# A change to a kernel

A Trainium2 kernel in raw Bass. Each change is traced through the code before it is run; then its result is given, and at the end why.

## The inputs

From the reference program:

~~~python
D_MODEL = 1024
BATCH = 1
SEQ = 256
DEPTH = 2
CHUNK = 64
SB_BLOCK = 128
EPS = 1e-6
GLA_HEADS = 4
GLA_HEAD_K = 64
GLA_HEAD_V = 128
GLA_DK = GLA_HEADS * GLA_HEAD_K
GLA_DV = GLA_HEADS * GLA_HEAD_V
GLA_GATE_RANK = 16
GLA_GATE_NORMALIZER = 16.0
SB_HEADS = 8
SB_HEAD_DIM = 64
SB_D = SB_HEADS * SB_HEAD_DIM
MIX_WIDTH = GLA_DV + SB_D
IN_WIDTH = 2 * GLA_DK + 2 * GLA_DV + GLA_GATE_RANK + 3 * SB_D
CONV_WIDTH = 31
D_FF = -(-8 * D_MODEL // (3 * 256)) * 256
N_EVEN = (DEPTH + 1) // 2
N_ODD = DEPTH // 2
DEPTH_2 = 1
RET_HEADS = 4
RET_QK_DIM = 256
RET_V_DIM = 256
RET_QK = RET_HEADS * RET_QK_DIM
RET_V = RET_HEADS * RET_V_DIM
POOL_WINDOWS = (2, 4, 8, 16)
POOL_GROUPS = 4
POOL_GROUP_DIM = 256
POOL_WIDTH = POOL_GROUPS * POOL_GROUP_DIM
N_BRANCH = 2
IN_WIDTH_2 = 2 * RET_QK + 2 * RET_V + POOL_WIDTH + N_BRANCH * D_MODEL
D_FF_2 = 2816
ROPE_BASE = 10000.0
NORM_EPS = 1e-6
FFN_RES_WEIGHT = 0.5
_drawn_inputs = setup_inputs
def setup_inputs(seed=0):
    out = dict(first_inputs(seed))
    for name, value in second_inputs(seed + 1).items():
        if name != "x":
            out[name + "_2"] = value
    return out
def setup_inputs(seed=0):
    import zlib
    import numpy as np
    out = dict(_drawn_inputs(seed))
    spreads = {}
    factors = {'hy_sb_q_norm': 4.607,
     'hy_sb_k_norm': 5.044,
     'cv_b_pw1': 5.343,
     'cv_ln_b': 5.667,
     'cv_b_pw2': 3.514,
     'norm_ffn1_2': 8.0,
     'norm_mix_2': 5.706,
     'gate_bias_2': 8.0,
     'pool_scale_2': 25.351,
     'norm_ffn2_2': 29.088,
     'norm_final_2': 8.269}
    for name, (base, spread) in spreads.items():
        noise = np.random.default_rng([zlib.crc32(name.encode()), seed]).standard_normal(out[name].shape)
        drawn = base * np.exp(spread * noise) if base else spread * noise
        out[name] = __import__('jax').numpy.asarray(drawn.astype(out[name].dtype))
    for name, factor in factors.items():
        out[name] = (out[name] * factor).astype(out[name].dtype)
    return out
~~~

## The kernel

This version passes the check below. Parts that the changes do not touch are left out, as marked.

~~~python
from contextlib import ExitStack
import concourse.bass as bass
from concourse import mybir
P = 128
D = 1024
T = 256
FC = 11
FAST = 8
UC = 2048
R = 4
S = 4
PIECES = {0: 4, 1: 2, 2: 2}
# ... lines 13 to 41 left out
    def up(self, name, *key, by=1):
        n = self.made[name] = self.made.get(name, 0) + by
        if key:
            assert self.counting or self.value[name, key] == n
            self.value[name, key] = n
        return self.sem(name), by
    def at(self, name, *key):
        name, key = self.same.get((name, key), (name, key))
        if self.counting:
            return self.sem(name), self.value.get((name, key), 1)
        return self.sem(name), self.value[name, key]
# ... lines 53 to 56 left out
class Banks:
    def __init__(self, signals):
        self.s, self.of, self.before = signals, {}, {}
# ... lines 60 to 62 left out
    def take(self, b, *key):
        self.of[key], self.before[key] = b, self.uses[b]
        self.uses[b] += 1
        return b
# ... lines 67 to 69 left out
    def room(self, *key):
        return self.s.sem(f"empty{self.of[key]}"), self.before[key]
    def full(self, *key):
        return self.s.up(f"full{self.of[key]}", *key)
    def filled(self, *key):
        return self.s.at(f"full{self.of[key]}", *key)
    def empty(self, *key):
        name = f"empty{self.of[key]}"
        self.s.value[name, key] = self.before[key] + 1
        return self.s.sem(name), 1
    def emptied(self, *key):
        return self.s.at(f"empty{self.of[key]}", *key)
class Waits:
    def __init__(self, engine):
        self.engine, self.met = engine, {}
    def wait_ge(self, sem, value):
        if self.met.get(sem.name, 0) < value:
            self.met[sem.name] = value
            self.engine.wait_ge(sem, value)
# ... lines 89 to 93 left out
def build(nc, xin, wst, wg, wg2, cst, par, brow, cosin, rmask, pmat, dft, w_dw, b_dw, out):
# ... lines 95 to 97 left out
    with ExitStack() as ctx:
        def sb(name, shape, dt=F32):
            return ctx.enter_context(nc.sbuf_tensor(name, shape, dt))
        sig = Signals(nc, ctx)
        banks = Banks(sig)
        raw = sb("raw", [P, R, UC])
        whi = sb("whi", [P, S, UC], F32R)
        wlo = sb("wlo", [P, S, UC], F32R)
        xh = sb("xh", [P, 8, T], F32R)
        xl = sb("xl", [P, 8, T], F32R)
        yh = sb("yh", [P, 8, T], F32R)
        yl = sb("yl", [P, 8, T], F32R)
# ... lines 110 to 120 left out
        ps = [ctx.enter_context(nc.psum_tensor(f"ps{i}", [P, 512], F32)) for i in range(8)]
# ... lines 122 to 150 left out
        def tcols(t):
            return slice(P * t, P * t + P)
# ... lines 153 to 155 left out
        U, n = {}, 0
# ... lines 157 to 186 left out
        def raw_free(n):
            return lo_at(users[n][-1])
        def lo_at(v):
            return sig.at("lo", v)
        def hi(e, q, v):
            if v < NU:
                q.wait_ge(*raw_ready(v))
                if v >= S:
                    q.wait_ge(*sig.at("used", v - S))
                e.copy(whi[:, v % S, :], raw_at(v)).then_inc(*sig.up("hi", v))
        def lo(e, q, v):
            if v < NU:
                q.wait_ge(*sig.at("hi", v))
                if v >= S:
                    q.wait_ge(*sig.at("used", v - S))
                e.scalar_tensor_tensor(out=wlo[:, v % S, :], in0=raw_at(v), scalar=1.0,
                                       in1=whi[:, v % S, :].bitcast(F32), op0=ALU.mult,
                                       op1=ALU.subtract).then_inc(*sig.up("lo", v))
        def piece(v, n, k):
            return v, slice(UC // n * k, UC // n * (k + 1))
        def hi_piece(e, q, v, n, k):
            q.wait_ge(*sig.at(f"raw{v}_{k}", v, k))
            s, cols = piece(v, n, k)
            e.copy(whi[:, s, cols], raw[:, s, cols]).then_inc(*sig.up("hi_piece", v, k))
        def lo_piece(e, q, v, n, k):
            s, cols = piece(v, n, k)
            q.wait_ge(*sig.at("hi_piece", v, k))
            e.tensor_tensor(wlo[:, s, cols], raw[:, s, cols], whi[:, s, cols].bitcast(F32),
# ... lines 215 to 217 left out
        def lo_quarter(e, q, v, k, ready="hi"):
            q.wait_ge(*sig.at(ready, v))
            if v >= S:
                q.wait_ge(*sig.at("used", v - S))
            cols = slice(UC // 4 * k, UC // 4 * k + UC // 4)
            e.scalar_tensor_tensor(out=wlo[:, v % S, cols], in0=raw_at(v)[:, cols], scalar=1.0,
                                   in1=whi[:, v % S, cols].bitcast(F32), op0=ALU.mult,
                                   op1=ALU.subtract).then_inc(*sig.up("lo", v) if k == 3 else sig.up("lo_quarter", v, k))
        def hi_half(e, q, v, k):
# ... lines 227 to 229 left out
            if v >= S:
                q.wait_ge(*sig.at("used", v - S))
            cols = slice(UC // 2 * k, UC // 2 * k + UC // 2)
            e.copy(whi[:, v % S, cols], raw_at(v)[:, cols]).then_inc(*sig.up("hi", v) if k else sig.up("hi_half", v))
# ... lines 234 to 237 left out
        def mm(e, o, a, b, start=True, stop=True, skip=False):
            return e.matmul(o, a, b, start=start, stop=stop, skip_group_check=skip)
        def tr(e, o, i):
            return e.transpose(o, i, ident[0:i.shape[0], 0:i.shape[0]])
        def h_at(stage, t, half):
            if stage is None:
                return sig.at(f"x{t}{half}", 0)
            if stage == "bp2":
                return sig.at("h_bias", t, half)
            return banks.emptied("acc", stage, t, half)
        def turn_x(e, q, name, after, t, half, src=None, to="x", ready=None):
            b = banks.take_turn(to, name, t, half)
            q.wait_ge(*banks.room(to, name, t, half))
            q.wait_ge(*(ready or h_at(after, t, half)))
            src = h[:, t, :] if src is None else src
            for i in range(4):
                k = 4 * half + i
                last = tr(e, ps[b][:, 128 * i:128 * i + 128], src[:, 128 * k:128 * k + 128])
            last.then_inc(*banks.full(to, name, t, half))
        def quarter(e, q, key, u, t, j, b, lh, ll, ready):
            if j == 0:
                banks.take(b, key, t)
                q.wait_ge(*banks.room(key, t))
            q.wait_ge(*ready(t, j))
            for k in range(4):
                q.wait_ge(*(sig.at("lo_piece", u + j, k // 2) if u + j in PIECES else lo_at(u + j)))
                kk = 4 * j + k
                s = (u + j) % S
                last = mm3(e, ps[b][:, :], lh[:, kk, tcols(t)], ll[:, kk, tcols(t)], whi[:, s, 512 * k:512 * k + 512],
                           wlo[:, s, 512 * k:512 * k + 512], kk == 0, kk == 7)
            if j == 1:
                last.then_inc(*banks.full(key, t))
                if t == 1:
                    sig.alias("used", (u + 1,), f"full{b}", (key, t))
            elif t == 1:
                last.then_inc(*sig.up("used", u))
        def x_of(name):
            return lambda t, j: banks.emptied("x", name, t, j)
        def chunk(e, q, key, u, ready, bank=(4, 5), lh=xh, ll=xl):
# ... lines 277 to 283 stand in the diff
                    banks.take(acc[half], "acc", stage, t, half)
                    q.wait_ge(*banks.room("acc", stage, t, half))
# ... lines 286 to 300 stand in the diff
                              whi[:, u % S, c], wlo[:, u % S, c], first and k == 0, last and k == 1)
                    if (last and stage == "n2") and t == 1 and k == 1 and half == 0:
                        end.then_inc(*banks.full("acc", stage, t, 0))
            if last:
                end.then_inc(*banks.full("acc", stage, t, 1))
                if t == 1:
                    sig.alias("used", (u,), f"full{acc[1]}", ("acc", stage, t, 1))
            elif t == 1:
                end.then_inc(*sig.up("used", u))
        ACC = ((0, 1), (2, 3))
        def xh_at(name, t, half):
            return sig.at("first_high", 0) if (name, t, half) == ("mix0", 0, 0) else sig.at("xh", name, t, half)
        def norm_act(e, q, name, after, t, x_free=None):
# ... lines 314 to 316 left out
        def norm_half_act(e, q, name, t, half, x_free=None):
            q.wait_ge(*banks.filled("x", name, t, half))
            if name == "nm":
# ... lines 320 to 330 left out
                e.copy(xh[:, 4 * half:4 * half + 4, tcols(t)],
# ... lines 332 to 336 left out
            for i in range(4):
                k = 4 * half + i
                last = e.activation(xh[:, k, tcols(t)], ps[b][:, 128 * i:128 * i + 128], ACT.Copy, bias=0.0,
# ... lines 340 to 348 left out
        def norm_half_dve(e, q, name, t, half):
            q.wait_ge(*xh_at(name, t, half))
            if name == "nm":
                at = (slice(None), slice(4 * half, 4 * half + 4), tcols(t))
# ... lines 353 to 356 left out
            for i in range(4):
                k = 4 * half + i
                last = e.scalar_tensor_tensor(out=xl[:, k, tcols(t)], in0=ps[b][:, 128 * i:128 * i + 128],
                                              scalar=parm(name, k), in1=xh[:, k, tcols(t)].bitcast(F32), op0=ALU.mult,
# ... lines 361 to 375 left out
        def residual(e, q, stage, before, t, acc, combined=None):
            q.wait_ge(*banks.filled("acc", stage, t, 1))
            for half in range(2):
                cols = slice(512 * half, 512 * half + 512)
                q.wait_ge(*(sig.at("combined", combined, t, half) if combined else h_at(before, t, half)))
                e.tensor_tensor(h[:, t, cols], ps[acc[half]][:, :], h[:, t, cols], ALU.add).then_inc(*banks.empty("acc", stage, t, half))
        def split_turned_act(e, q, to, name, t, half, dh, gain=None, y_free=None):
# ... lines 383 to 386 left out
            if gain is None:
                a = e.activation(dh[:, 4 * half:4 * half + 4, tcols(t)],
                                 ps[b][:, :].rearrange("p (k c) -> p k c", k=4), ACT.Copy, bias=0.0, scale=1.0)
            else:
                for i in range(4):
                    a = e.activation(dh[:, 4 * half + i, tcols(t)], ps[b][:, 128 * i:128 * i + 128], ACT.Copy, bias=0.0,
                                     scale=gain)
            a.then_inc(*sig.up("turned_hi", to, name, t, half))
        def split_turned_dve(e, q, to, name, t, half, dh, dl, gain=None):
            q.wait_ge(*sig.at("turned_hi", to, name, t, half))
            b = banks.of[to, name, t, half]
            if gain is None:
                at = (slice(None), slice(4 * half, 4 * half + 4), tcols(t))
                d = e.tensor_tensor(dl[at], ps[b][:, :].rearrange("p (k c) -> p k c", k=4), dh[at].bitcast(F32),
                                    ALU.subtract)
            else:
                for i in range(4):
                    at = (slice(None), 4 * half + i, tcols(t))
# ... lines 405 to 407 left out
        FF = {"ffn0": ("ff0", 1.0, "hy", "mix1", "mix0"), "ffn1": ("ff1", 1.0, "cv", "n1", "mix1"),
# ... lines 409 to 422 left out
        def tensor_hidden(e, q, f, j):
            b = banks.take(7 if 0 < j <= FAST else 6, "hid", f, j)
            q.wait_ge(*banks.room("hid", f, j))
# ... lines 426 to 429 left out
            last.then_inc(*banks.full("hid", f, j))
        def tensor_fast(e, q, f, u, j, products):
            s = u % S
            b11, t1, b21, b22 = (slice(512 * k, 512 * k + 512) for k in range(4))
            for p in products:
# ... lines 435 to 437 left out
                if j == 0:
                    banks.take(b, "fast", f, p)
                    q.wait_ge(*banks.room("fast", f, p))
                q.wait_ge(*lo_at(u))
# ... lines 442 to 448 left out
                if j == FAST - 1:
                    last.then_inc(*banks.full("fast", f, p))
# ... lines 451 to 454 left out
        def tensor_ffn(e, q, f):
            units, weight, before, following, _ = FF[f]
# ... lines 457 to 507 left out
        def scalar_hidden(e, q, f, j):
            q.wait_ge(*banks.filled("hid", f, j))
            q.wait_ge(*sig.at("used", ff_down(U[FF[f][0]], FAST - 2 if j < FAST + 2 else FAST - 1)))
            k0 = 2 * (j % 4)
            e.activation(yh[:, k0:k0 + 2, :], halves(banks.of["hid", f, j]), ACT.Copy, bias=0.0,
                         scale=1.0).then_inc(*sig.up("yh", f, j))
        def scalar_turned(e, q, f, j):
# ... lines 515 to 524 left out
            if j >= 2:
                q.wait_ge(*sig.at("used", ff_down(U[FF[f][0]], j - 2)))
# ... lines 527 to 532 left out
        def scalar_mixed(e, q, f, j):
            v = ff_down(U[FF[f][0]], j)
            q.wait_ge(*sig.at("mixed", v, 3))
            q.wait_ge(*(sig.at("used", ff_down(U[FF[f][0]], j - 1)) if j else sig.at("y_free", FF[f][4])))
            e.copy(mixh, mix).then_inc(*sig.up("mixed_hi", v))
        def scalar_ffn(e, q, f):
            units, weight, before, following, _ = FF[f]
# ... lines 540 to 608 left out
        def vector_hidden(e, q, f, j):
            k0 = 2 * (j % 4)
# ... lines 611 to 647 left out
        def vector_combine(e, q, f, steps):
# ... lines 649 to 652 left out
            def part(t, half):
# ... lines 654 to 696 left out
        def vector_ffn(e, q, f):
            units, weight, before, following, _ = FF[f]
# ... lines 699 to 805 left out
        def tensor_heads(e, q, name, t):
            b = banks.take_turn("turned", name, t)
            q.wait_ge(*banks.room("turned", name, t))
# ... lines 809 to 811 left out
            last.then_inc(*banks.full("turned", name, t))
# ... lines 813 to 848 left out
        def tensor_gate_rank(e, q):
            b = banks.take_turn("glT")
            q.wait_ge(*banks.room("glT"))
# ... lines 852 to 862 left out
            last.then_inc(*banks.full("glT"))
# ... lines 864 to 867 left out
        def tensor_gate_log(e, q):
            b = banks.take_turn("gate_log")
            q.wait_ge(*banks.room("gate_log"))
# ... lines 871 to 874 left out
            last.then_inc(*banks.full("gate_log"))
# ... lines 876 to 897 left out
        def tensor_decays(e, q):
            b = banks.take_turn("rest")
            q.wait_ge(*banks.room("rest"))
# ... lines 901 to 903 left out
            last.then_inc(*banks.full("rest"))
            b = banks.take_turn("decay")
            q.wait_ge(*banks.room("decay"))
# ... lines 907 to 910 left out
            last.then_inc(*banks.full("decay"))
# ... lines 912 to 920 left out
        def tensor_z_scores(e, q, pair):
            heads = (2 * pair, 2 * pair + 1)
            for i in heads:
                banks.take(i % 2, "z", i)
                q.wait_ge(*banks.room("z", i))
# ... lines 926 to 928 left out
            for s0, t0 in ((0, 0), (128, 128)):
                for i in heads:
                    rows = slice(64 * (i % 2), 64 * (i % 2) + 64)
                    last = mm(e, ps[i % 2][:, t0 + s0:t0 + s0 + 256 - t0], skT[rows, pair, s0:s0 + 128], sqT[rows, pair, t0:256])
                    if s0:
                        last.then_inc(*banks.full("z", i))
# ... lines 935 to 969 left out
        def tensor_z_between(e, q, i):
            bt = ps[i % 2]
            banks.take(i % 2, "between", i)
            q.wait_ge(*banks.room("between", i))
# ... lines 974 to 979 left out
            last.then_inc(*banks.full("between", i))
# ... lines 981 to 992 left out
        def tensor_z_values(e, q, pair):
            heads = (2 * pair, 2 * pair + 1)
            bk, c0 = 2 + pair // 2, 256 * (pair % 2)
            if pair % 2 == 0:
                banks.take(bk, "sb", pair // 2)
                q.wait_ge(*banks.room("sb", pair // 2))
# ... lines 999 to 1007 left out
            last.then_inc(*(banks.full("sb", pair // 2) if pair % 2 else sig.up("z_read", pair)))
# ... lines 1009 to 1017 left out
        def tensor_turn_q(e, q):
            b = banks.take_turn("gqT")
            q.wait_ge(*banks.room("gqT"))
# ... lines 1021 to 1026 left out
            last.then_inc(*banks.full("gqT"))
# ... lines 1028 to 1037 left out
        def tensor_state(e, q, t):
            bank = [banks.take_turn("update", 2 * t + c) for c in range(2)]
            for c in range(2):
                q.wait_ge(*banks.room("update", 2 * t + c))
            q.wait_ge(*sig.at("keys", 0))
            q.wait_ge(*banks.emptied("gv", t))
            for j in range(2):
                for c in range(2):
# ... lines 1046 to 1048 left out
                    if j:
                        last.then_inc(*banks.full("update", 2 * t + c))
# ... lines 1051 to 1072 left out
        def tensor_queried(e, q, t):
            b = banks.take_turn("queried", t)
            q.wait_ge(*banks.room("queried", t))
# ... lines 1076 to 1082 left out
            last.then_inc(*banks.full("queried", t))
# ... lines 1084 to 1125 left out
        def tensor_hybrid(e, q):
# ... lines 1127 to 1132 left out
            for t in range(2):
                banks.take(2 + t, "sq", t)
                q.wait_ge(*banks.room("sq", t))
# ... lines 1136 to 1158 left out
            for t in range(2):
                tensor_high(e, q, t, 1, (2, 3))
                tensor_high_rest(e, q, t, 1, (2, 3))
                tensor_low(e, q, t, 1, (0, 1, 2, 3)).then_inc(*banks.full("sq", t))
# ... lines 1163 to 1453 left out
        xn = ar(6144, 2, 1024)
# ... lines 1455 to 1461 left out
        bn, mv = st[:, 32:80].rearrange("p (t c) -> p t c", t=2), st[:, 80:84]
# ... lines 1463 to 1492 left out
        def tensor_prepare(e, q, m):
            q.wait_ge(*sig.at("wk_lo", 0))
            q.wait_ge(*sig.at("ek_lo", 0))
            for half in range(2):
                b = banks.take(2 + half, "spec", m, half)
                q.wait_ge(*banks.room("spec", m, half))
                f0, n = MS[m]
                mm(e, ps[b][0:n, :], ek[0:96, f0:f0 + n],
                   wk[0:96, 512 * half:512 * half + 512]).then_inc(*banks.full("spec", m, half))
# ... lines 1502 to 1540 left out
        def tensor_forward(e, q, c):
            at, n = CH[c]
            for t in range(2):
                for j in range(at // 256, (at + n) // 256):
                    q.wait_ge(*sig.at("u_lo", j, t))
                for m in range(3):
                    b, c0, group = freq_at(c, m)
                    first = m == 0 or freq_at(c, m - 1)[2] != group
                    if t == 0 and first:
                        banks.take(b, "freq", c, group)
                        q.wait_ge(*banks.room("freq", c, group))
# ... lines 1552 to 1555 left out
                    if t == 1 and (m == 2 or freq_at(c, m + 1)[2] != group):
                        last.then_inc(*banks.full("freq", c, group))
        def tensor_last_forward(e, q, t, ms):
# ... lines 1559 to 1561 left out
            for m in ms:
                b, c0, group = freq_at(2, m)
                first = m == 0 or freq_at(2, m - 1)[2] != group
                if t == 0 and first:
                    banks.take(b, "freq", 2, group)
                    q.wait_ge(*banks.room("freq", 2, group))
                    q.wait_ge(*sig.at("fl", 0))
                f0, w = MS[m]
                mm(e, ps[b][0:w, c0:c0 + n], fh[:, t, f0:f0 + w], uh[:, t, at_], t == 0 and first, False, skip=True)
                mm(e, ps[b][0:w, c0:c0 + n], fl[:, t, f0:f0 + w], uh[:, t, at_], False, False, skip=True)
            q.wait_ge(*sig.at("u_lo", 3, t))
            for m in ms:
                b, c0, group = freq_at(2, m)
                f0, w = MS[m]
                last = mm(e, ps[b][0:w, c0:c0 + n], fh[:, t, f0:f0 + w], ul[:, t, at_], False, t == 1, skip=True)
            if t == 1:
                last.then_inc(*banks.full("freq", 2, group))
        def product_parts(c):
            at, n = CH[c]
            (bc, cc, _), (bs, cs_, _) = (freq_at(c, m) for m in range(2))
            return ((prod[:, k, 0:n] for k in (0, 1, 2)), (spec[:, k, at:at + n] for k in range(2)),
                    (ps[bc][:, cc:cc + n], ps[bs][:, cs_:cs_ + n]))
        def vector_real(e, q, c):
            (re, other, _), (kr, ki), (fr, fi) = product_parts(c)
# ... lines 1586 to 1599 left out
        def vector_imag_first(e, q, c):
            (_, _, im), (_, ki), (fr, _) = product_parts(c)
# ... lines 1602 to 1606 left out
        def vector_imag(e, q, c):
            (_, other, im), (kr, _), (_, fi) = product_parts(c)
# ... lines 1609 to 1625 left out
        def freq_part(c, m):
            at, n = CH[c]
            src = (prod[:, 0, 0:n], prod[:, 2, 0:n], spec[0:65, 2, at:at + n])[m]
            rows = slice(0, KS[m])
# ... lines 1630 to 1634 left out
        def scalar_freq(e, q, c, parts=(0, 1, 2)):
            for m in parts:
                hi_, _, src = freq_part(c, m)
# ... lines 1638 to 1644 left out
        def vector_freq(e, q, c, parts=(0, 1, 2)):
            for m in parts:
# ... lines 1647 to 1649 left out
        def conv_bank(t, c):
            return 6 + t if c == 2 else 2 * t + c
        def tensor_inverse(e, q, c, t):
            at, n = CH[c]
            b = banks.take(conv_bank(t, c), "conv", t, c)
            q.wait_ge(*banks.room("conv", t, c))
            for m in range(3):
                q.wait_ge(*sig.at("freq_lo", c, m))
                h_, l_, _ = freq_part(c, m)
                rows = slice(0, KS[m])
                last = mm3(e, ps[b][:, 0:n], gh[rows, m, tcols(t)], gl[rows, m, tcols(t)], h_, l_, m == 0, m == 2)
            last.then_inc(*banks.full("conv", t, c))
        def vector_stats(e, q, t, part):
            c = max(0, part - 1)
            b, c0 = conv_bank(t, c), 256 if part == 1 else 0
            q.wait_ge(*banks.filled("conv", t, c))
            e.bn_stats(bn[:, t, 6 * part:6 * part + 6], ps[b][:, c0:c0 + 256]).then_inc(*sig.up("bn", t, part))
        def vector_moments(e, q, t):
            for part in range(4):
                q.wait_ge(*sig.at("bn", t, part))
            e.bn_aggr(mv[:, 2 * t:2 * t + 2], bn[:, t, :]).then_inc(*sig.up("v"))
            q.wait_ge(*sig.last("v"))
            e.tensor_scalar(mv[:, 2 * t + 1:2 * t + 2], mv[:, 2 * t + 1:2 * t + 2], EPS, None,
                            ALU.add).then_inc(*sig.up("ln_var", t))
        def vector_shift(e, q, t):
            q.wait_ge(*sig.at("ln_rstd", t))
            e.scalar_tensor_tensor(out=st[:, 88 + t:89 + t], in0=mv[:, 2 * t:2 * t + 1], scalar=-1.0,
                                   in1=mv[:, 2 * t + 1:2 * t + 2], op0=ALU.mult, op1=ALU.mult).then_inc(*sig.up("ln_shift", t))
# ... lines 1678 to 1684 stand in the diff
            q.wait_ge(*sig.at("ln_shift", t))
            q.wait_ge(*sig.at("freq_lo", 2, 1))
            for part in range(4):
                q.wait_ge(*sig.at("bn", t, part))
            e.activation(xn[:, t, at:at + n], ps[conv_bank(t, c)][:, 0:n], ACT.Identity, bias=st[:, 88 + t:89 + t],
                         scale=mv[:, 2 * t + 1:2 * t + 2]).then_inc(*banks.empty("conv", t, c))
        def tensor_normed(e, q, t, half):
# ... lines 1692 to 1707 stand in the diff
                    q.wait_ge(*banks.filled("freq", 2, g))
# ... lines 1709 to 1715 stand in the diff
                d.then_inc(*sig.up("first_act", 0))
                return
            for k in (c - 1, c):
                d = e.activation(act[:, k, tcols(t)], ps[b][:, P * (k % 4):P * (k % 4) + P], ACT.Silu,
                                 scale=parm("ln_g", k), bias=parm("ln_b", k))
            if c % 4 == 3:
                d.then_inc(*banks.empty("normed", t, half))
                q.wait_ge(*banks.emptied("normed", t, half))
            else:
                d.then_inc(*sig.up("a"))
                q.wait_ge(*sig.last("a"))
            for g in range(2):
                q.wait_ge(*banks.filled("freq", 2, g))
            e.copy(yh[w], act[w]).then_inc(*sig.up("act_hi", t, c))
        def vector_remainder(e, q, t, c):
            w = (slice(None), slice(c - 1, c + 1), tcols(t))
            q.wait_ge(*sig.at("act_hi", t, c))
            if (t, c) == (0, 1):
                q.wait_ge(*sig.at("first_act", 0))
            e.tensor_tensor(yl[w], act[w], yh[w].bitcast(F32), ALU.subtract).then_inc(*sig.up("act_lo", t, c))
        def tensor_conv(e, q):
            x = x_of("mix1")
            for j in range(4):
                u = U["pw1"] + 2 * j
                for t in range(2):
                    banks.take(4 + t, "pw1", j, t)
                    for i in range(2):
                        if i == 0:
                            q.wait_ge(*banks.room("pw1", j, t))
                        q.wait_ge(*x(t, i))
                        q.wait_ge(*lo_at(u + i))
                        s = (u + i) % S
                        for k in range(4):
                            kk = 4 * i + k
                            last = mm3(e, ps[4 + t][:, :], xh[:, kk, tcols(t)], xl[:, kk, tcols(t)],
                                       whi[:, s, 512 * k:512 * k + 512], wlo[:, s, 512 * k:512 * k + 512], kk == 0, kk == 7)
                        if i == 1:
                            last.then_inc(*banks.full("pw1", j, t))
# ... lines 1754 to 1763 left out
            q.wait_ge(*sig.at("gl", 0))
            tensor_inverse(e, q, 0, 0)
            tensor_last_forward(e, q, 1, (0, 1))
            tensor_last_forward(e, q, 0, (2,))
            tensor_last_forward(e, q, 1, (2,))
            tensor_inverse(e, q, 0, 1)
            tensor_inverse(e, q, 1, 0)
            tensor_inverse(e, q, 2, 0)
# ... lines 1772 to 1783 stand in the diff
            out_part(e, q, "cv", u + 1, 1, 2, yh, yl, ACC[1])
            q.wait_ge(*sig.at("act_lo", 0, 5))
            out_part(e, q, "cv", u + 2, 0, 4, yh, yl, ACC[0])
            q.wait_ge(*sig.at("act_lo", 0, 7))
            out_part(e, q, "cv", u + 3, 0, 6, yh, yl, ACC[0], last=True)
            q.wait_ge(*sig.at("act_lo", 1, 5))
            out_part(e, q, "cv", u + 2, 1, 4, yh, yl, ACC[1])
            for half in range(2):
                turn_x(e, q, "ffn1", "cv", 0, half)
            q.wait_ge(*sig.at("act_lo", 1, 7))
            out_part(e, q, "cv", u + 3, 1, 6, yh, yl, ACC[1], last=True)
            sig.alias("y_free", ("mix1",), "full3", ("acc", "cv", 1, 1))
        def scalar_conv(e, q):
            u = U["pw1"]
# ... lines 1798 to 1803 left out
                    scalar_glu(e, q, j, 1)
                elif j == 2:
                    scalar_glu(e, q, 2, 1)
                    scalar_freq(e, q, 0)
                else:
                    scalar_freq(e, q, 1, (0, 1))
                    scalar_glu(e, q, 3, 1)
                    scalar_freq(e, q, 1, (2,))
                hi(e, q, u + 2 * j + 5)
# ... lines 1813 to 1823 stand in the diff
            hi(e, q, u + 5)
            norm_act(e, q, "ffn1", "cv", 0, sig.at("x_free", "mix1"))
            hi(e, q, u + 6)
        def vector_conv(e, q):
            u = U["pw1"]
            norm_dve(e, q, "mix1", 1)
            lo(e, q, u + 3)
            for j in range(2):
                vector_glu_sum(e, q, j, 0)
                if j:
                    vector_glu_low(e, q, j - 1, 1)
                vector_glu_product(e, q, j, 0)
                if j:
                    lo(e, q, u + 2 * j + 3)
                vector_glu_sum(e, q, j, 1)
                vector_glu_low(e, q, j, 0)
                vector_glu_product(e, q, j, 1)
                lo(e, q, u + 2 * j + 4)
            vector_glu_sum(e, q, 2, 0)
# ... lines 1843 to 1848 stand in the diff
            vector_products(e, q, 0)
# ... lines 1850 to 1856 stand in the diff
            vector_imag_first(e, q, 1)
            vector_imag(e, q, 1)
            vector_glu_sum(e, q, 3, 1)
            vector_third(e, q, 1)
            vector_glu_product(e, q, 3, 1)
            vector_freq(e, q, 1, (0, 1))
            vector_glu_low(e, q, 3, 1)
            vector_freq(e, q, 1, (2,))
            vector_stats(e, q, 0, 0)
            vector_products(e, q, 2)
            vector_freq(e, q, 2)
            for part in range(1, 4):
                vector_stats(e, q, 0, part)
            vector_moments(e, q, 0)
            vector_stats(e, q, 1, 0)
            vector_stats(e, q, 1, 1)
            vector_shift(e, q, 0)
            vector_normed(e, q)
# ... lines 1875 to 1889 stand in the diff
            vector_remainder(e, q, 1, 5)
            vector_remainder(e, q, 1, 7)
            lo(e, q, u + 11)
            u = U["pw2"]
            lo(e, q, u + 4)
            lo(e, q, u + 5)
            residual(e, q, "cv", "bp2", 0, ACC[0])
            norm_dve(e, q, "ffn1", 0)
            residual(e, q, "cv", "bp2", 1, ACC[1])
            lo(e, q, u + 6)
        def gpsimd_conv(e, q):
            norm_pool(e, q, "mix1", 1)
            q.wait_ge(*sig.at("ld_bp2", 0))
            for t in range(2):
                for half in range(2):
                    cols = slice(512 * half, 512 * half + 512)
# ... lines 1906 to 1909 left out
            for t in range(2):
                q.wait_ge(*sig.at("ln_var", t))
                root(e, q, mv[:, 2 * t + 1:2 * t + 2], 1, "ln_rstd", t)
# ... lines 1913 to 1929 left out
        GBANK = {"v": (4, 5, 6), "g0": (2, 3, 0), "g1": (4, 5, 2)}
# ... lines 1931 to 1937 left out
        def vector_group_sum(e, q, g, k):
            v = RU[g]
            b11, b21, b22, b12 = (raw_at(v + i) for i in (0, 2, 3, 6))
            if k == 1:
                q.wait_ge(*sig.at("x_low", "sums"))
                if g == "g0":
                    q.wait_ge(*lo_at(RU["v"] + 1))
# ... lines 1945 to 1953 left out
            elif k == 4:
                q.wait_ge(*lo_at(v))
# ... lines 1956 to 1958 left out
            else:
                q.wait_ge(*lo_at(v + 2))
# ... lines 1961 to 1963 left out
        def tensor_product(e, q, g, p):
# ... lines 1965 to 1967 left out
            if key:
                banks.take(b, g, key)
                q.wait_ge(*banks.room(g, key))
            else:
                q.wait_ge(*sig.at("part", g, {3: 1, 4: 0, 6: 2}[p]))
            if p in (0, 2, 5):
                t, half = {0: (0, 0), 2: (0, 1), 5: (1, 1)}[p]
                q.wait_ge(*x_low(t, half))
                ah, al = (y[:, 4 * half:4 * half + 4, tcols(t)] for y in (xh, xl))
# ... lines 1977 to 1980 left out
            q.wait_ge(*lo_at(v))
            for k in range(4):
                c = slice(512 * k, 512 * k + 512)
                last = mm3(e, ps[b][:, :], ah[:, k, :], al[:, k, :], whi[:, v % S, c], wlo[:, v % S, c],
# ... lines 1985 to 1987 left out
        def scalar_part(e, q, g, i):
            bx, bz, _ = GBANK[g]
# ... lines 1990 to 1993 left out
            e.activation(group_dst(g, t, j), ps[b][:, :], ACT.Copy, bias=0.0,
                         scale=(minus if j else rstd)[:, t:t + 1]).then_inc(*sig.up("part", g, i))
        def vector_part(e, q, g, i):
            bx, bz, by = GBANK[g]
            p, b, t, j, parts = ((2, by, 0, 0, (0,)), (3, bz, 0, 1, (2,)), (6, bx, 1, 1, (1, 3)), (5, by, 1, 0, (3,)))[i]
            q.wait_ge(*sig.at("made", g, p))
            for n in parts:
                q.wait_ge(*sig.at("part", g, n))
# ... lines 2002 to 2027 left out
        def tensor_pooled(e, q, g):
            b = banks.take_turn("pooled", g)
            q.wait_ge(*banks.room("pooled", g))
# ... lines 2031 to 2038 left out
            last.then_inc(*banks.full("pooled", g))
# ... lines 2040 to 2100 left out
        def tensor_turned(e, q, key, u, n, j):
            if j == 0:
                banks.take(4 + n, key, n)
                q.wait_ge(*banks.room(key, n))
            for t in range(2):
                q.wait_ge(*x_low(t, j))
            q.wait_ge(*lo_at(u + j))
# ... lines 2108 to 2113 left out
            if j == 1:
                last.then_inc(*banks.full(key, n))
# ... lines 2116 to 2119 left out
        def vector_rotary(e, q, key, n):
# ... lines 2121 to 2123 left out
            q.wait_ge(*lo_at(RU["g0"] + 1))
# ... lines 2125 to 2137 left out
        def tensor_ret_scores(e, q, i):
            hh, b = 2 * (i % 2), i % 2
            banks.take(b, "sc", i)
            q.wait_ge(*banks.room("sc", i))
# ... lines 2142 to 2148 left out
            last.then_inc(*banks.full("sc", i))
# ... lines 2150 to 2162 left out
        def tensor_ret_values(e, q, i):
            vc = slice(256 * i, 256 * i + 256)
            s, c0 = sc[i % 2], 256 * (i % 2)
            if i % 2 == 0:
                for t in range(2):
                    banks.take(2 + t, "pv", t, i // 2)
                    q.wait_ge(*banks.room("pv", t, i // 2))
# ... lines 2170 to 2173 left out
            mm(e, ps[3][:, c0:c0 + 256], s[:, 256:384], vn[:, 1, vc], start=False,
               stop=True).then_inc(*(banks.full("pv", 1, i // 2) if i % 2 else sig.up("pv", i)))
# ... lines 2176 to 2216 left out
        def tensor_ret(e, q):
# ... lines 2218 to 2239 left out
            q.wait_ge(*lo_at(u))
            for g in range(4):
                banks.take(g, "pw", g)
                q.wait_ge(*banks.room("pw", g))
# ... lines 2244 to 2249 left out
                last.then_inc(*banks.full("pw", g))
# ... lines 2251 to 2550 left out
        def vector_out(e, q):
# ... lines 2552 to 2556 left out
            for half in range(2):
                cols = slice(512 * half, 512 * half + 512)
                q.wait_ge(*banks.filled("acc", "n2", 1, half))
                q.wait_ge(*sig.at("combined", "n2", 1, half))
                e.tensor_tensor(h[:, 1, cols], ps[ACC[1][half]][:, :], h[:, 1, cols],
                                ALU.add).then_inc(*banks.empty("acc", "n2", 1, half))
# ... lines 2563 to 2571 left out
        def sync_program(e, q):
# ... lines 2573 to 2576 left out
            def load_piece(v, n, k):
                s, cols = piece(v, n, k)
                src = wst[v][P // n * k:P // n * k + P // n, :].rearrange("a (b c) -> (a b) c", b=n)
                e.dma_start(raw[:, v, cols], src).then_inc(*sig.up(f"raw{v}_{k}", v, k, by=16))
# ... lines 2581 to 2598 left out
            for v in range(R, NR):
# ... lines 2600 to 2605 left out
                if v == U["ff0"] + 31:
                    q.wait_ge(*sig.at("used", ff_down(U["ff0"], FAST - 1)))
# ... lines 2608 to 2613 left out
                if v == raw_of[R0] + 4:
                    q.wait_ge(*sig.at("used", ff_down(U["ffa"], FAST - 1)))
# ... lines 2616 to 2621 left out
            q.wait_ge(*sig.at("used", ff_down(U["ffb"], FAST - 1)))
# ... lines 2623 to 2671 left out
        def _(e):
            sync_program(e, Waits(e))
        @block.tensor
        def _(e):
            tensor_program(e, Waits(e))
        @block.scalar
        def _(e):
            scalar_program(e, Waits(e))
        @block.vector
        def _(e):
            vector_program(e, Waits(e))
        @block.gpsimd
        def _(e):
# ... lines 2685 to 2695 left out
    half = 128
# ... lines 2697 to 2824 left out
~~~

## The check

Each version is built for the chip and then run in the instruction-level simulator with its race detector on. The run must end, and the outputs must be finite and agree with the reference within bounds. A version can fail by a data race, a semaphore race, a deadlock, NaN or inf, wrong values, a read of memory that it has not written, or a refusal by the build. The simulator fills memory that was never written with NaN and refuses most reads of bytes that still belong to an earlier tile.

## Change 1, to the kernel above

~~~diff
--- before.py
+++ after.py
@@ -277,7 +277,7 @@
             for t in range(2):
                 for j in range(2):
                     quarter(e, q, key, u, t, j, bank[t], lh, ll, ready)
-        def out_part(e, q, stage, u, t, k0, lh, ll, acc, first=False, last=False, high=None, low=None):
+        def out_part(e, q, stage, u, t, k0, lh, ll, acc, first=False, last=False, high=None, low=None, ahead=None):
             q.wait_ge(*(sig.at("hi", u) if low else lo_at(u)))
             if first:
                 for half in range(2):
@@ -286,15 +286,15 @@
             parts = [(k, half, slice(1024 * k + 512 * half, 1024 * k + 512 * half + 512)) for k in range(2)
                      for half in range(2)]
             if low:
-                q.wait_ge(*high)
                 for k, half, c in parts:
+                    q.wait_ge(*(ahead if ahead and k == 0 else high))
                     mm(e, ps[acc[half]][:, :], lh[:, k0 + k, tcols(t)], whi[:, u % S, c], first and k == 0, False)
+                q.wait_ge(*lo_at(u))
+                for k, half, c in parts:
+                    mm(e, ps[acc[half]][:, :], lh[:, k0 + k, tcols(t)], wlo[:, u % S, c], False, False)
                 q.wait_ge(*low)
                 for k, half, c in parts:
-                    mm(e, ps[acc[half]][:, :], ll[:, k0 + k, tcols(t)], whi[:, u % S, c], False, False)
-                q.wait_ge(*lo_at(u))
-                for k, half, c in parts:
-                    end = mm(e, ps[acc[half]][:, :], lh[:, k0 + k, tcols(t)], wlo[:, u % S, c], False, False)
+                    end = mm(e, ps[acc[half]][:, :], ll[:, k0 + k, tcols(t)], whi[:, u % S, c], False, False)
             else:
                 for k, half, c in (sorted(parts, key=lambda x: x[1]) if last and stage == "n2" and t == 1 else parts):
                     end = mm3(e, ps[acc[half]][:, :], lh[:, k0 + k, tcols(t)], ll[:, k0 + k, tcols(t)],
@@ -1678,7 +1678,9 @@
         def vector_normed(e, q):
             q.wait_ge(*sig.at("ln_rstd", 0))
             q.wait_ge(*sig.at("freq_lo", 2, 1))
-            e.tensor_scalar(xn[:, 0, 0:512], ps[conv_bank(0, 0)][:, 0:512], mv[:, 0:1], mv[:, 1:2], ALU.subtract,
+            e.tensor_scalar(xn[:, 0, 0:256], ps[conv_bank(0, 0)][:, 0:256], mv[:, 0:1], mv[:, 1:2], ALU.subtract,
+                            ALU.mult).then_inc(*sig.up("first_normed", 0))
+            e.tensor_scalar(xn[:, 0, 256:512], ps[conv_bank(0, 0)][:, 256:512], mv[:, 0:1], mv[:, 1:2], ALU.subtract,
                             ALU.mult).then_inc(*banks.empty("conv", 0, 0))
         def scalar_normed(e, q, t, c):
             at, n = CH[c]
@@ -1692,16 +1694,21 @@
             b = (4, 6)[t] + half
             banks.take(b, "normed", t, half)
             q.wait_ge(*banks.room("normed", t, half))
+            if (t, half) == (0, 0):
+                q.wait_ge(*sig.at("first_normed", 0))
+                for k in range(2):
+                    last = tr(e, ps[b][:, P * k:P * k + P], xn[:, 0, P * k:P * k + P])
+                last.then_inc(*sig.up("first_turn", 0))
             for c in ((0,), (1, 2))[half]:
                 q.wait_ge(*banks.emptied("conv", t, c))
-            for i in range(4):
+            for i in range(2 if (t, half) == (0, 0) else 0, 4):
                 k = 4 * half + i
                 last = tr(e, ps[b][:, P * i:P * i + P], xn[:, t, P * k:P * k + P])
             last.then_inc(*banks.full("normed", t, half))
         def scalar_silu(e, q, t, c):
             half, w = c // 4, (slice(None), slice(c - 1, c + 1), tcols(t))
             b = (4, 6)[t] + half
-            q.wait_ge(*banks.filled("normed", t, half))
+            q.wait_ge(*(sig.at("first_turn", 0) if (t, c) == (0, 1) else banks.filled("normed", t, half)))
             q.wait_ge(*sig.at("freq_lo", 2, 2))
             if (t, c) == (0, 1):
                 for g in range(2):
@@ -1709,7 +1716,7 @@
                 for k in (0, 1):
                     d = e.activation(yh[:, k, tcols(0)], ps[b][:, P * k:P * k + P], ACT.Silu, scale=parm("ln_g", k),
                                      bias=parm("ln_b", k))
-                d.then_inc(*sig.up("act_hi", 0, 1))
+                    d.then_inc(*(sig.up("act_hi", 0, 1) if k else sig.up("first_hi", 0)))
                 for k in (0, 1):
                     d = e.activation(act[:, k, tcols(0)], ps[b][:, P * k:P * k + P], ACT.Silu, scale=parm("ln_g", k),
                                      bias=parm("ln_b", k))
@@ -1772,12 +1779,13 @@
             tensor_inverse(e, q, 1, 1)
             tensor_inverse(e, q, 2, 1)
             tensor_normed(e, q, 0, 0)
+            u = U["pw2"]
+            out_part(e, q, "cv", u, 0, 0, yh, yl, ACC[0], first=True, high=sig.at("act_hi", 0, 1),
+                     low=sig.at("act_lo", 0, 1), ahead=sig.at("first_hi", 0))
+            tensor_normed(e, q, 1, 0)
             tensor_normed(e, q, 0, 1)
-            u = U["pw2"]
-            out_part(e, q, "cv", u, 0, 0, yh, yl, ACC[0], first=True, high=sig.at("act_hi", 0, 1), low=sig.at("act_lo", 0, 1))
-            tensor_normed(e, q, 1, 0)
+            out_part(e, q, "cv", u + 1, 0, 2, yh, yl, ACC[0], high=sig.at("act_hi", 0, 3), low=sig.at("act_lo", 0, 3))
             tensor_normed(e, q, 1, 1)
-            out_part(e, q, "cv", u + 1, 0, 2, yh, yl, ACC[0], high=sig.at("act_hi", 0, 3), low=sig.at("act_lo", 0, 3))
             q.wait_ge(*sig.at("act_lo", 1, 1))
             out_part(e, q, "cv", u, 1, 0, yh, yl, ACC[1], first=True)
             q.wait_ge(*sig.at("act_lo", 1, 3))
@@ -1813,11 +1821,13 @@
             scalar_freq(e, q, 2)
             e.preload_act_table_set("silu_and_others")
             scalar_normed(e, q, 0, 1)
+            scalar_silu(e, q, 0, 1)
             scalar_normed(e, q, 0, 2)
-            scalar_silu(e, q, 0, 1)
-            for c in range(3):
-                scalar_normed(e, q, 1, c)
-            for t, c in ((0, 3), (1, 1), (1, 3), (0, 5), (0, 7), (1, 5), (1, 7)):
+            scalar_normed(e, q, 1, 0)
+            scalar_silu(e, q, 0, 3)
+            scalar_normed(e, q, 1, 1)
+            scalar_normed(e, q, 1, 2)
+            for t, c in ((1, 1), (1, 3), (0, 5), (0, 7), (1, 5), (1, 7)):
                 scalar_silu(e, q, t, c)
             u = U["pw2"]
             hi(e, q, u + 4)
@@ -1843,6 +1853,7 @@
             vector_glu_low(e, q, 1, 1)
             vector_glu_product(e, q, 2, 0)
             lo(e, q, u + 7)
+            lo(e, q, u + 8)
             vector_glu_sum(e, q, 2, 1)
             vector_glu_low(e, q, 2, 0)
             vector_glu_product(e, q, 2, 1)
@@ -1850,7 +1861,6 @@
             vector_glu_low(e, q, 2, 1)
             vector_freq(e, q, 0)
             vector_glu_sum(e, q, 3, 0)
-            lo_quarter(e, q, u + 8, 0)
             vector_glu_product(e, q, 3, 0)
             vector_real(e, q, 1)
             vector_glu_low(e, q, 3, 0)
@@ -1875,15 +1885,12 @@
             vector_stats(e, q, 1, 2)
             vector_stats(e, q, 1, 3)
             vector_moments(e, q, 1)
-            lo_quarter(e, q, u + 8, 1)
+            lo_quarter(e, q, u + 9, 0)
             vector_shift(e, q, 1)
             vector_remainder(e, q, 0, 1)
-            lo_quarter(e, q, u + 8, 2)
-            lo_quarter(e, q, u + 8, 3)
-            lo_quarter(e, q, u + 9, 0)
-            vector_remainder(e, q, 0, 3)
             for k in range(1, 4):
                 lo_quarter(e, q, u + 9, k)
+            vector_remainder(e, q, 0, 3)
             for t, c in ((1, 1), (1, 3), (0, 5), (0, 7)):
                 vector_remainder(e, q, t, c)
             lo(e, q, u + 10)
~~~

### Trace

1. The hunks in order.
- `out_part` gains `ahead`. On its `low` path the k=0 products may wait on `ahead`, and the `wlo` products now precede the `ll` products. Banks are `acc`, here 0 and 1.
- `vector_normed` splits one 512-column op on bank 0 into two of 256. New semaphore `first_normed`; buffer `xn[:,0,:]`.
- `tensor_normed(0,0)` turns columns 0 and 1 into bank 4 early, signals `first_turn`, then turns 2 and 3. `scalar_silu(0,1)` waits on `first_turn`.
- `scalar_silu(0,1)` adds `first_hi` after `yh[:,0]`.
- `tensor_conv` reorders the `tensor_normed` and `out_part` calls.
- `scalar_conv` reorders `scalar_normed` and `scalar_silu`.
- `vector_conv` does all of `lo(u+8)` early, removes its quarters, and moves the quarters of u+9.

2. `out_part`. Parts run (k,half) = (0,0),(0,1),(1,0),(1,1). The first call waits `first_hi` for the k=0 pair and `act_hi(0,1)` for k=1. `start` is `first and k == 0`, so each of banks 0 and 1 gets one start, on its first matmul. All later ones add. Is `wlo` read before it is written? `q.wait_ge(*lo_at(u))` stands before that loop. Is `yl`? `q.wait_ge(*low)` stands before the last loop. The call for u+1 has `ahead=None`, so all four parts wait `high`. The three product sets are the same; only their order of summation differs. `end` comes from the last loop. This closes.

3. Room for that accumulator. `banks.room("acc", ...)` needs bank 0 emptied by the second op of `vector_normed` and bank 1 by `scalar_normed(0,1)`. The latter now stands directly ahead of `scalar_silu(0,1)` on ScalarE, so it does not wait for the accumulator. Only the second Vector op carries `banks.empty("conv", 0, 0)`, and it follows the first in the same FIFO queue. The count is unchanged.

4. The `xn` columns. The first Vector op writes 0:256 and increments `first_normed`. TensorE waits that and reads `xn[:,0,0:128]` and `xn[:,0,128:256]`. Columns 256:512 are read at i=2,3, after `q.wait_ge(*banks.emptied("conv", t, c))` with c=0. Both reads are covered. Both operands are legal fp32 PSUM reads on VectorE with SBUF outputs.

5. Bank 4. In `tensor_normed(0,0)`, b = 4+0 = 4. The first two transposes write bytes 0:1024 and the second increments `first_turn`. PE order makes both complete by then. TensorE then waits only for `emptied("conv",0,0)`, which VectorE raises, and writes bytes 1024:2048 of bank 4 with i=2,3.
On ScalarE, `scalar_silu(0,1)` now waits `first_turn`, `freq_lo(2,2)` and `filled("freq",2,g)`. It then issues four activations reading `ps[4][:,0:128]` and `ps[4][:,128:256]`, all 128 partitions.
Bytes are disjoint, but is the bank kept from two engines at once?

6. Look for an order. From ScalarE to TensorE: the i=2,3 transposes have no wait on `first_hi`, `act_hi` or `first_act`. The waits on `first_hi` and `act_hi` come only in the following `out_part`. `room("normed",0,0)` was met earlier and covers the bank's previous user only. From TensorE to ScalarE: `filled("normed",0,0)` was the wait ordering all four transposes ahead of the read, and for (0,1) it has been replaced. `freq_lo(2,2)` and the `freq` fills precede the inverse matmuls. `emptied("conv",0,0)` comes from VectorE after its second op, which does not wait for ScalarE. No path exists either way.

7. Can they overlap in time? VectorE finishes the first 256 columns and starts the second op immediately. The two early transposes run meanwhile. When they finish, the second Vector op is near its end, since it has only 256 columns. ScalarE did `scalar_normed(0,1)` from `ln_shift(0)`, which VectorE raises before `vector_normed`, so it is free at about the same moment. Four activations of 128 columns, over 180 ns each on the ScalarE page's formula, give a long window into which transposes 2 and 3 fall. The Trainium skill's PSUM page says a TensorE write and a ScalarE read in one bank and quadrant at once raise `PSUM_COLLISION`, disjoint columns included, and that guarding must be by bank, not by address. The split breaks that.

8. Is another printed place of the kernel already built this way? `turn_x` signals `full` after its fourth transpose. `tensor_forward` signals after a bank's last group member. `residual` reads an accumulator after `filled`. The n2 case signals half 0 in a bank of its own. None shows a reader let in while TensorE still has unguarded writes to that bank.

9. `first_hi`. ScalarE increments it after `yh[:,0]`, and TensorE reads only k0+0 = 0 on it. `act_hi(0,1)` comes after `yh[:,1]`. Each semaphore has one producer at this point. `first_act` stays on the last `act` write. Closed.

10. Deadlock in the reordering. TensorE: normed(0,0), out u, normed(1,0), normed(0,1), out u+1, normed(1,1). Out u needs `act_lo(0,1)`. VectorE reaches it after stats, moments and shift of t=1, whose conv banks are filled before normed(0,0). Normed(1,0) uses bank 6, emptied by `scalar_normed(0,2)`, and needs conv(1,0), emptied by `scalar_normed(1,0)`. Both stand ahead of `scalar_silu(0,3)`. Silu(0,3) waits `filled("normed",0,0)`, already signalled before out u. Normed(0,1) needs conv(0,1) and conv(0,2), both emptied. Out u+1 needs `act_lo(0,3)`, reached after the u+9 quarters. Normed(1,1) uses bank 7 and needs conv(1,1) and conv(1,2), emptied before silu(1,1). No cycle.

11. `lo(u+8)`. Order of `lo` increments is u+7, u+8, u+9, then u+10, as before. It needs `hi(u+8)` and `used(u+4)`. Unit u+4 belongs to pw1 j=2, whose inputs `lo(u+4)` and `lo(u+5)` come earlier. The line issuing `hi(u+8)` is left out; the printed `hi(u+2*j+5)` closes j=2 with u+9. Should it stand after `scalar_freq(0)`, a cycle would form, but no printed line shows that. The four u+9 quarters are all still issued, k=3 carrying `lo`.

12. Three new semaphore names are added; the total used cannot be formed from the printed lines. SBUF use does not grow.

13. The fault found is step 6: ScalarE's reads of bank 4 against TensorE's transposes 2 and 3 into bank 4, ordered by nothing and close in time. Values would come out right if disjoint columns were all that mattered, so the remaining chance of a pass lies in the checker judging by bytes only. The forecast is a PSUM bank conflict, met in the first half of `tensor_normed(0,0)`.

Verdict before the run: it fails with a data race (chance of passing: 35 in 100).

### Result

The version failed with a data race.

~~~text
PsumBankConflict: PSUM bank conflict (core 0): Activation READ(ps4) and the earlier PE WRITE(ps4) both use PSUM bank 4, partitions 0-31, and nothing orders them: the earlier instruction is PE instruction #1715 and engine Activation is only synchronized with PE instructions through #1713.
Prior Instruction I-2488 :  PE Matmult out=[dt.float32@ps4_set+384:[[512, 128], [1, 128]]] in=[dt.float32@kc_set:[[770, 128], [1, 128]], dt.float32@AR_set+6528:[[14080, 128], [1, 128]]] start_tensor_calc=True stop_tensor_calc=True is_transpose=True tile_size=(128, 128) tile_position=(0, 0)  update:S[full4]++1
Current Instruction I-7490 : ACT Activation wait:S[full5]>=15 out=[dt.float32r@yh_set:[[2048, 128], [1, 128]]] in=[dt.float32@ps4_set:[[512, 128], [1, 128]], dt.float32@pr_set+67:[[83, 128], [1, 1]], dt.float32@pr_set+59:[[83, 128], [1, 1]], 0] func=ActivationFunctionType.Silu  update:S[first_hi]++1
~~~

## Trying a fix

Step 6 of the trace found it. PE #1715 writes `ps4` from +384 and raises `full4`, so it is transpose i=3. The Activation raising `first_hi` is known to follow PE only through #1713, consistent with `first_turn`. Transposes 2 and 3 must follow `first_act`; placing them after `out_part` keeps the early start.

~~~diff
--- before.py
+++ after.py
@@ -1691,13 +1691,17 @@
             e.activation(xn[:, t, at:at + n], ps[conv_bank(t, c)][:, 0:n], ACT.Identity, bias=st[:, 88 + t:89 + t],
                          scale=mv[:, 2 * t + 1:2 * t + 2]).then_inc(*banks.empty("conv", t, c))
-        def tensor_normed(e, q, t, half):
+        def tensor_normed(e, q, t, half, rest=False):
             b = (4, 6)[t] + half
-            banks.take(b, "normed", t, half)
-            q.wait_ge(*banks.room("normed", t, half))
-            if (t, half) == (0, 0):
-                q.wait_ge(*sig.at("first_normed", 0))
-                for k in range(2):
-                    last = tr(e, ps[b][:, P * k:P * k + P], xn[:, 0, P * k:P * k + P])
-                last.then_inc(*sig.up("first_turn", 0))
+            if rest:
+                q.wait_ge(*sig.at("first_act", 0))
+            else:
+                banks.take(b, "normed", t, half)
+                q.wait_ge(*banks.room("normed", t, half))
+                if (t, half) == (0, 0):
+                    q.wait_ge(*sig.at("first_normed", 0))
+                    for k in range(2):
+                        last = tr(e, ps[b][:, P * k:P * k + P], xn[:, 0, P * k:P * k + P])
+                    last.then_inc(*sig.up("first_turn", 0))
+                    return
             for c in ((0,), (1, 2))[half]:
                 q.wait_ge(*banks.emptied("conv", t, c))
@@ -1783,4 +1787,5 @@
             out_part(e, q, "cv", u, 0, 0, yh, yl, ACC[0], first=True, high=sig.at("act_hi", 0, 1),
                      low=sig.at("act_lo", 0, 1), ahead=sig.at("first_hi", 0))
+            tensor_normed(e, q, 0, 0, True)
             tensor_normed(e, q, 1, 0)
             tensor_normed(e, q, 0, 1)
~~~

ScalarE's four reads of bank 4 end before `first_act`, which transposes 2 and 3 now await, and `scalar_silu(0,3)` still awaits `full4`. The new risk is a deadlock: `out_part` for u needs `act_lo(0,1)`, and neither it nor `first_act` depends on `scalar_silu(0,3)`, so no cycle forms. No semaphore is added and the bank is taken once. A fault hidden later, in the reordered loads or remainders, remains possible but less likely than a pass. Chance of passing: 83 in 100.

The patched version passed the check.

The run confirms the cure: transposes 2 and 3 come after ScalarE's four reads of bank 4, and the reordered `lo` calls and remainders stop nothing in simulation; the change reorders no load. The patched version was not run on a chip. It gives up the overlap of these transposes with those reads. They and `out_part` for u share the TensorE queue, where only their order changes. The explicit `first_act` wait is not proven necessary: `act_lo(0,1)`, awaited in that `out_part`, already follows `first_act` through `vector_remainder`.

## Why change 1 failed

The rule is the Trainium skill's PSUM page: accesses of two engines to one bank and quadrant must be ordered, whatever the address. Before the change, `banks.filled("normed", t, half)` put all four transposes ahead of the first Silu. The page reports `PSUM_COLLISION` even at disjoint columns, and mostly wrong data for colliding readers, so on a chip the run could raise that error and the Silu could read wrong values if the two overlap in time.

The trace in hindsight. The forecast was right, and steps 5 and 6 decided it. Step 13 is false in "met in the first half of `tensor_normed(0,0)`": the reported write is the last transpose of that call, as step 7 itself implies. Step 7's "free at about the same moment" is a guess at timing that the message does not need, since it reports missing order. Step 6 is false in "precede the inverse matmuls": `tensor_inverse(e, q, 0, 0)` is issued before the `tensor_last_forward` calls that raise the `freq` fills. The fills and `freq_lo(2,2)` do precede the transposes, so its conclusion holds. The result settles step 13's doubt whether the checker judges by bytes only: it judges by bank. Step 11 rests on the left-out line that issues `hi(u+8)`; the patched version keeps the early `lo(u+8)` and passed, so no deadlock arises from it.

To carry over. When a wait for a whole PSUM bank is replaced by an earlier signal after part of its writes, check that the reader is ordered with every later access of another engine to that bank and quadrant, disjoint columns included.
